# Layer-1 FFN head and final-norm tail: reordered operand twist, second FFN pair computed directly, final norm split in two stages, engine reassignment

A Trainium2 kernel in Tile, reviewed for correctness before it was run.

## The reference

~~~python
import math
import jax, jax.numpy as jnp
from jax import lax
import numpy as np
D_MODEL = 1024
BATCH = 1
SEQ = 1024
DEPTH = 2
N_MIXERS = 2
N_META = 16
POOL_WINDOWS = (2, 4, 8, 16)
N_POOL_GROUPS = len(POOL_WINDOWS)
POOL_GC = D_MODEL // N_POOL_GROUPS
HEAD_DIM = 64
N_HEADS = D_MODEL // (2 * HEAD_DIM)
V_DIM = 2 * HEAD_DIM
Q_BLOCK = 128
N_BUCKETS = 32
MAX_DISTANCE = 128
D_FF = ((8 * D_MODEL + 3 * 256 - 1) // (3 * 256)) * 256
N_POOL_LAYERS = (DEPTH + 1) // 2
N_ATTN_LAYERS = DEPTH // 2
RMS_EPS = 1e-6
NEG_INF = -1e30
kernel_name = "hybrid_pool_diffattn_swiglu"
def rms_norm(x, g):
    xf = x.astype(jnp.float32)
    y = xf * lax.rsqrt(jnp.mean(xf * xf, axis=-1, keepdims=True) + RMS_EPS)
    return (y * g.astype(jnp.float32)).astype(x.dtype)
def pool_mixer(h, w_groups, scale):
    B, L, D = h.shape
    hf = h.astype(jnp.float32)
    c0 = jnp.concatenate([jnp.zeros((B, 1, D), jnp.float32), jnp.cumsum(hf, axis=1)], axis=1)
    t = jnp.arange(L)
    outs = []
    for g, w in enumerate(POOL_WINDOWS):
        sl = slice(g * POOL_GC, (g + 1) * POOL_GC)
        cg = c0[:, :, sl]
        lead = jnp.concatenate([jnp.zeros((B, w - 1, POOL_GC), jnp.float32), cg[:, : L + 1 - w]], axis=1)
        cnt = jnp.minimum(t + 1, w).astype(jnp.float32)[None, :, None]
        pooled = (cg[:, 1:] - lead) / cnt - hf[:, :, sl]
        outs.append(pooled.astype(h.dtype) @ w_groups[g])
    return jnp.concatenate(outs, axis=-1) * scale
def t5_causal_bucket(rel):
    n = jnp.maximum(rel, 0)
    max_exact = N_BUCKETS // 2
    nf = jnp.maximum(n, max_exact).astype(jnp.float32)
    large = max_exact + (jnp.log(nf / max_exact) / math.log(MAX_DISTANCE / max_exact)
                         * (N_BUCKETS - max_exact)).astype(jnp.int32)
    large = jnp.minimum(large, N_BUCKETS - 1)
    return jnp.where(n < max_exact, n, large)
def diff_attention(h, w_qkv, w_o, lq1, lk1, lq2, lk2, subln_g, rel_bias, lambda_init):
    B, L, D = h.shape
    Lp = ((L + Q_BLOCK - 1) // Q_BLOCK) * Q_BLOCK
    pad = ((0, 0), (0, Lp - L), (0, 0))
    qkv = h @ w_qkv
    q, k, v = jnp.split(qkv, 3, axis=-1)
    q = jnp.pad(q, pad).reshape(B, Lp, N_HEADS, 2, HEAD_DIM).transpose(0, 2, 3, 1, 4)
    k = jnp.pad(k, pad).reshape(B, Lp, N_HEADS, 2, HEAD_DIM).transpose(0, 2, 3, 1, 4)
    v = jnp.pad(v, pad).reshape(B, Lp, N_HEADS, V_DIM).transpose(0, 2, 1, 3).astype(jnp.float32)
    lam = (jnp.exp(jnp.sum(lq1.astype(jnp.float32) * lk1.astype(jnp.float32)))
           - jnp.exp(jnp.sum(lq2.astype(jnp.float32) * lk2.astype(jnp.float32))) + lambda_init)
    scale = 1.0 / math.sqrt(HEAD_DIM)
    kpos = jnp.arange(Lp)
    def block(i):
        q0 = i * Q_BLOCK
        qb = lax.dynamic_slice_in_dim(q, q0, Q_BLOCK, axis=3)
        rel = (q0 + jnp.arange(Q_BLOCK))[:, None] - kpos[None, :]
        bias = rel_bias[t5_causal_bucket(rel)].astype(jnp.float32).transpose(2, 0, 1)
        s = jnp.einsum('bhmqd,bhmkd->bhmqk', qb, k).astype(jnp.float32) * scale + bias[None, :, None]
        s = jnp.where(rel >= 0, s, NEG_INF)
        p = jax.nn.softmax(s, axis=-1)
        a = p[:, :, 0] - lam * p[:, :, 1]
        return jnp.einsum('bhqk,bhkv->bhqv', a, v)
    o = lax.map(block, jnp.arange(Lp // Q_BLOCK))
    o = o.transpose(1, 0, 3, 2, 4).reshape(B, Lp, N_HEADS, V_DIM)[:, :L]
    o = rms_norm(o, subln_g) * (1.0 - lambda_init)
    return o.reshape(B, L, D).astype(h.dtype) @ w_o
def swiglu(h, w_gate, w_up, w_down):
    return (jax.nn.silu(h @ w_gate) * (h @ w_up)) @ w_down
def setup_inputs(seed: int = 0) -> dict:
    key = jax.random.key(seed)
    ks = jax.random.split(key, 20)
    f32 = jnp.float32
    nrm = lambda k, s, sc: jax.random.normal(k, s, f32) * sc
    D, F = D_MODEL, D_FF
    return {
        "x": nrm(ks[0], (BATCH, SEQ, D), 1.0),
        "meta_tokens": nrm(ks[1], (N_META, D), 1.0),
        "rel_bias": nrm(ks[2], (N_BUCKETS, N_HEADS), 0.5),
        "mix_norm_g": 1.0 + nrm(ks[3], (DEPTH, D), 0.05),
        "ffn_norm_g": 1.0 + nrm(ks[4], (DEPTH, D), 0.05),
        "pool_w": nrm(ks[5], (N_POOL_LAYERS, N_POOL_GROUPS, POOL_GC, POOL_GC), POOL_GC ** -0.5),
        "pool_scale": 1.0 + nrm(ks[6], (N_POOL_LAYERS, D), 0.1),
        "attn_w_qkv": nrm(ks[7], (N_ATTN_LAYERS, D, 3 * D), D ** -0.5),
        "attn_w_o": nrm(ks[8], (N_ATTN_LAYERS, D, D), D ** -0.5),
        "lambda_q1": nrm(ks[9], (N_ATTN_LAYERS, HEAD_DIM), 0.1),
        "lambda_k1": nrm(ks[10], (N_ATTN_LAYERS, HEAD_DIM), 0.1),
        "lambda_q2": nrm(ks[11], (N_ATTN_LAYERS, HEAD_DIM), 0.1),
        "lambda_k2": nrm(ks[12], (N_ATTN_LAYERS, HEAD_DIM), 0.1),
        "subln_g": 1.0 + nrm(ks[13], (N_ATTN_LAYERS, V_DIM), 0.05),
        "ffn_w_gate": nrm(ks[14], (DEPTH, D, F), D ** -0.5),
        "ffn_w_up": nrm(ks[15], (DEPTH, D, F), D ** -0.5),
        "ffn_w_down": nrm(ks[16], (DEPTH, F, D), F ** -0.5),
        "final_norm_g": 1.0 + nrm(ks[17], (D,), 0.05),
    }
def reference(x, meta_tokens, rel_bias, mix_norm_g, ffn_norm_g, pool_w, pool_scale,
              attn_w_qkv, attn_w_o, lambda_q1, lambda_k1, lambda_q2, lambda_k2, subln_g,
              ffn_w_gate, ffn_w_up, ffn_w_down, final_norm_g):
    B = x.shape[0]
    meta = jnp.broadcast_to(meta_tokens.astype(x.dtype)[None], (B, N_META, D_MODEL))
    h = jnp.concatenate([meta, x], axis=1)
    for i in range(DEPTH):
        hn = rms_norm(h, mix_norm_g[i])
        j = i // N_MIXERS
        if i % N_MIXERS == 0:
            h = h + pool_mixer(hn, pool_w[j], pool_scale[j])
        else:
            lambda_init = 0.8 - 0.6 * math.exp(-0.3 * i)
            h = h + diff_attention(hn, attn_w_qkv[j], attn_w_o[j], lambda_q1[j], lambda_k1[j],
                                   lambda_q2[j], lambda_k2[j], subln_g[j], rel_bias, lambda_init)
        h = h + swiglu(rms_norm(h, ffn_norm_g[i]), ffn_w_gate[i], ffn_w_up[i], ffn_w_down[i])
    h = rms_norm(h, final_norm_g)
    return h[:, N_META:]
_drawn_inputs = setup_inputs
def setup_inputs(seed=0):
    import zlib
    import numpy as np
    out = dict(_drawn_inputs(seed))
    spreads = {}
    factors = {}
    for name, (base, spread) in spreads.items():
        noise = np.random.default_rng([zlib.crc32(name.encode()), seed]).standard_normal(out[name].shape)
        drawn = base * np.exp(spread * noise) if base else spread * noise
        out[name] = __import__('jax').numpy.asarray(drawn.astype(out[name].dtype))
    for name, factor in factors.items():
        out[name] = (out[name] * factor).astype(out[name].dtype)
    return out
~~~

## The kernel before

This version passed the check below.

Parts that the change does not touch are left out, as marked.

~~~python
import math
from contextlib import ExitStack, nullcontext
import numpy as np
import concourse.bass as bass
import concourse.tile as tile
from concourse import mybir
F32 = mybir.dt.float32
F32R = mybir.dt.float32r
AF = mybir.ActivationFunctionType
ALU = mybir.AluOpType
AX = mybir.AxisListType
P = 128
D = 1024
KT = D // P
N_META = 16
SEQ = 1024
L = SEQ + N_META
F = 2816
FT = F // P
NH = 8
HD = 64
WC = (348, 348, 344)
C0 = (0, 348, 696)
NCH = 3
WMAX = 348
XW = 384
HALO = 16
BANDW = P + HALO
ZPAD = 164
NWARM = 12
HOLD = 5
START = "s0 s2 m0 s4 t1 m1 h1 g00 q0 s6 l1 t0 q1 g01 m2 h0 m3 o p1 a0 q2 q3 a1 a2 l0 p0 t2 n g10 g11 x h2 r l2 p2"
FINLAG = (0, 14, 7)
LASTPOOL = 3
PAIRS = {1: 0, 3: 2, 5: 4, 7: 6}
OUTS = ({0: 0, 2: 1, 4: 3, 6: 5, 7: 7}, PAIRS, PAIRS)
JOB = 6
NPRE = 3
EARLY = 4
HALF = 512
OFF1 = {1: 0, 2: 512, 0: 768}
W1 = {1: 512, 2: 256, 0: 256}
NT = 6
NRING = 5
PLAN = [1, 0, 1, 2, 1, 0, 2, 13]
PLANB = [4, 3, 2, 6, 0, 3, 2, 1]
# ... lines 47 to 50 left out
KB = 116
NKB = 9
NBUCK = 32
MAXDIST = 128
EPS = 1e-6
NEG = -1e30
LAMBDA_INIT = 0.8 - 0.6 * math.exp(-0.3 * 1)
BW = 240
NU = BW + P - 1
VCOLS = {"mix0": 0, "ffn0": 8, "mix1": 16, "ffn1": 24, "fin": 32, "pscale": 40, "subg": 48}
PACE = {1: (1, 0.75, 1, 1, 0.7), 2: (4, 1, 1, 1.5, 0.7)}
ORD = {getattr(mybir.EngineType, n) for n in ("PE","Activation","DVE","Pool",)}
def kblocks(n):
    return [(b, min(KB, L - b * KB)) for b in range(-(-n // KB))]
def drain(*gens):
    gens = list(gens)
    while gens:
        for g in list(gens):
            if next(g, gens) is gens:
                gens.remove(g)
def fill(gen, n):
    for _ in range(n):
        next(gen, None)
def weave(main, side):
    debt = 0.0
    for lead in side:
        debt += lead or 0.0
        while debt >= 1.0:
            next(main, None)
            debt -= 1.0
def seq(*gens):
    for g in gens:
        yield from g
class Trunk:
    def __init__(self, ctx, tc, ap):
        self.ctx, self.tc, self.nc, self.ap = ctx, tc, tc.nc, ap
        nc = self.nc
        self.const = ctx.enter_context(tc.tile_pool(name="const", bufs=1))
        self.xnp = ctx.enter_context(tc.tile_pool(name="xnp", bufs=6))
        self.wk = ctx.enter_context(ExitStack())
        self.wp = self.wk.enter_context(tc.tile_pool(name="wp", bufs=4))
        self.keep = self.wk.enter_context(tc.tile_pool(name="keep", bufs=1))
        self.tw = WMAX
        self.nd = 0
        self.psA = ctx.enter_context(tc.tile_pool(name="psA", bufs=2, space=bass.MemoryType.PSUM))
        self.psB = ctx.enter_context(tc.tile_pool(name="psB", bufs=4, space=bass.MemoryType.PSUM))
        c = self.const
        self.ident = c.tile([P, P], F32, name="ident")
        self.ones = c.tile([P, P], F32, name="ones")
        self.vec = c.tile([P, 49], F32, name="vec")
        self.eps = c.tile([P, 1], F32, name="eps")
        self.flip = c.tile([P, P], F32, name="flip")
# ... lines 103 to 105 left out
        self.pre = {0: {"w": {}}}
    def gcol(self, nm, k):
        o = VCOLS[nm] + k
        return self.vec[:, o : o + 1]
    def psb(self, nm):
        return self.psB.tile([P, 512], F32, tag="b", name=nm)
    def psa(self, nm):
        return self.psA.tile([P, 2, 512], F32, tag="a", name=nm)
    def slot(self, i, dt, nm):
        return self.keep.tile([P, 3 * WMAX], dt, tag=f"d{i}", name=nm)
    def small(self, dt, nm):
        return self.keep.tile([P, WMAX], dt, tag="ah", bufs=7, name=nm)
    def fetch_w(self, src, pool, nm, tag, raw=None):
        if raw is None:
            raw = self.wp.tile([P, D], F32, tag="raw", bufs=2, name=f"raw_{nm}")
        self.nc.sync.dma_start(raw, src)
        return raw, pool, nm, tag
    def split_w(self, raw, pool, nm, tag, eng=None, pieces=1):
        nc = self.nc
        eng = eng or nc.vector
        if pool is self.keep:
            wh, wl = (self.slot(2 * self.nd + i, F32R, f"{nm}_{s}")[:, :D] for i, s in enumerate("hl"))
            self.nd = (self.nd + 1) % 4
        else:
            wh = pool.tile([P, D], F32R, tag=f"{tag}h", name=f"{nm}_h")
            wl = pool.tile([P, D], F32R, tag=f"{tag}l", name=f"{nm}_l")
        nc.scalar.copy(wh, raw)
        step = D // pieces
        for o in range(0, D, step):
            sl = slice(o, o + step)
            eng.tensor_tensor(wl[:, sl], raw[:, sl], wh[:, sl].bitcast(F32), op=ALU.subtract)
        return wh, wl
    def load_w(self, src, pool, nm, tag, eng=None, pieces=1):
        return self.split_w(*self.fetch_w(src, pool, nm, tag), eng, pieces)
    def mm3(self, out, w, x, first, last, skip=False):
        nc = self.nc
        wh, wl = w
        xh, xl = x
        nc.tensor.matmul(out, wh, xh, start=first, stop=False, skip_group_check=skip)
        nc.tensor.matmul(out, wh, xl, start=False, stop=False, skip_group_check=skip)
        nc.tensor.matmul(out, wl, xh, start=False, stop=last, skip_group_check=skip)
    def rstd_gen(self, out, h, a, b, nm, lag=9, wide=False, ys=None):
        nc = self.nc
        w = b - a
        acc = self.tp.tile([P, self.tw], F32, tag="acc", bufs=3, name=f"acc_{nm}")
        terms = [acc]
        if ys:
            nc.scalar.activation(self.warm, next(ys)[:, 0:1].bitcast(F32), AF.Sqrt, bias=self.eps, scale=0.0)
        late = []
        for k in range(KT):
            if ys:
                next(ys)
                if late:
                    late.pop()()
            sq = self.tp.tile([P, self.tw], F32, tag="sq", bufs=4, name=f"sq_{nm}_{k}")
            nc.scalar.activation(sq[:, :w], h[:, k, a:b], AF.Square)
            if ys and k == LASTPOOL + 1:
                acc = self.tp.tile([P, self.tw], F32, tag="acc", bufs=3, name=f"acc2_{nm}")
                terms.append(acc)
                n = 0
            elif ys and k == KT - 1:
                terms.append(sq)
            elif k:
                eng = nc.vector if (ys and k > LASTPOOL) or (w > WMAX and k % 2) else nc.gpsimd
                def add(eng=eng, acc=acc, x=(acc if n else prev), sq=sq):
                    eng.tensor_tensor(acc[:, :w], x[:, :w], sq[:, :w], op=ALU.add)
                if ys and eng is nc.vector:
                    late.append(add)
                else:
# ... lines 175 to 178 left out
            prev = sq
        for _ in range(lag):
            yield
        yield from self.rstd_tail(out, terms, w, nm, wide)
    def stat_mm(self, ps, t, w, i):
        blk = [(j, min(KB, w - j)) for j in range(0, w, KB)]
        for j, (o, n) in enumerate(blk):
            c = i * len(blk) + j
            self.nc.tensor.matmul(ps[:n, c : c + 1], t[:, o : o + n], self.ones[:, 0:1], start=True, stop=True)
    def rstd_tail(self, out, terms, w, nm, wide=False, ps=None):
        nc = self.nc
        acc = terms[0]
        if wide:
            pair = self.psa(f"msr_{nm}")
        given = ps is not None
        if not given:
            ps = pair[:, 0, :] if wide else self.psb(f"ms_{nm}")
        blk = [(j, min(KB, w - j)) for j in range(0, w, KB)]
        ncol, nt = len(blk), len(terms)
        rows = min(n for _, n in blk)
        st = self.tp.tile([P, 3, 5], F32, tag="st", bufs=2, name=f"st_{nm}")
        for i, t in enumerate(terms):
            if not given:
                self.stat_mm(ps, t, w, i)
        parts = [(0, ncol, KB)] if rows == KB else [(0, ncol - 1, KB), (ncol - 1, ncol, rows)]
        for c0, c1, n in parts:
            src = ps[:n, c0:c1]
            if nt > 1:
                src = st[:n, 2, c0:c1]
                nc.vector.tensor_reduce(src, ps[:n, : nt * ncol].rearrange("p (i j) -> p j i", j=ncol)[:, c0:c1, :], op=ALU.add, axis=AX.X)
            nc.scalar.activation(st[:n, 0, c0:c1], src, AF.Sqrt, bias=self.eps[:n], scale=1.0 / D)
            nc.vector.reciprocal(st[:n, 1, c0:c1], st[:n, 0, c0:c1])
        yield
        pr = pair[:, 1, :] if wide else self.psb(f"mr_{nm}")
        for j, (o, n) in enumerate(blk):
            nc.tensor.matmul(pr[:, o : o + n], st[:n, 1, j : j + 1].to_broadcast([n, P]), self.ident[:n, :n], start=True, stop=True)
        nc.scalar.copy(acc[:, :w], pr[:, :w])
        out[nm] = acc
    def rstd(self, h, a, b, nm, lag=0):
        out = {}
        drain(self.rstd_gen(out, h, a, b, nm, lag))
        return out[nm]
    def norm_gen(self, out, h, c, a, b, g, nm, lag=9, npool=3, acc=None, wide=False, ps=None):
# ... lines 222 to 227 left out
        xh = self.xnp.tile([P, KT, XW], F32R, tag="xx", name=f"xh_{nm}")
        xl = self.xnp.tile([P, KT, XW], F32R, tag="xx", name=f"xl_{nm}")
        for k in range(KT):
            t = self.tp.tile([P, WMAX], F32, tag="xt", bufs=3, name=f"xt_{nm}_{k}")
# ... lines 232 to 236 left out
        out[c] = (xh, xl)
    def norm_split(self, h, c, a, b, g, nm, lag=9, npool=3):
        out = {}
        drain(self.norm_gen(out, h, c, a, b, g, nm, lag, npool))
        return out[c]
    def new_h(self, nm, cs=range(NCH)):
        pools = (self.keep, self.keep, self.hp2)
        return [pools[c].tile([P, KT, WMAX], F32, tag=f"h{c}", name=f"h{c}_{nm}") for c in cs]
    def open_ffn_pools(self, ctx):
        tc = self.tc
        self.fp = ctx.enter_context(tc.tile_pool(name="fp", bufs=7, reuse_waits="tile"))
        self.tp = ctx.enter_context(tc.tile_pool(name="tp", bufs=2, reuse_waits="tile"))
        self.hp2 = ctx.enter_context(tc.tile_pool(name="hp2", bufs=1, reuse_waits="tile"))
    def band_setup(self, mx, raw):
        nc = self.nc
        zero = self.tp.tile([P, WMAX], F32, tag="xt", bufs=3, name="zero")[:, :ZPAD]
        self.bt = mx.tile([P, ZPAD + 4 * (BANDW + ZPAD)], F32R, name="bt")
        self.bdl = mx.tile([P, 4, HALO], F32R, name="bdl")
# ... lines 255 to 263 left out
        for g in range(4):
            d = raw[g // 2][:, 2 * BANDW + (g % 2) * HALO : 2 * BANDW + (g % 2) * HALO + HALO]
            nm = f"bt0_{g}"
            t = self.fp.tile([P, WMAX], F32R, tag="al", name=nm) if g % 2 else self.small(F32R, nm)
# ... lines 268 to 271 left out
    def tok_tile(self, c):
        n = WC[c] + (HALO if c else 0)
        return self.xnp.tile([P, 3, D], F32, tag="xx", name=f"tr_{c}"), [min(P, n - P * j) for j in range(3)]
# ... lines 275 to 283 left out
    def tok_tools(self, c, raw, rows):
        nc = self.nc
        xh = self.xnp.tile([P, 3, D], F32R, tag="xx", name=f"th_{c}")
        xl = self.xnp.tile([P, 3, D], F32R, tag="xx", name=f"tl_{c}")
        st = [self.tp.tile([P, 3], F32, tag="tst", bufs=6, name=f"tst_{c}_{j}") for j in range(3)]
        def stat(j):
# ... lines 290 to 292 left out
            nc.vector.reciprocal(st[j][:r, 2:3], st[j][:r, 1:2])
        def hi(j, eng):
            r = rows[j]
            rs = st[j][:r, 2:3]
# ... lines 297 to 321 left out
    def pool_split(self, c, ps, ks, pp):
        nc = self.nc
        w = WC[c]
        for k in ks:
            ph = self.small(F32R, f"ph_{c}_{k}")
            nc.scalar.activation(ph[:, :w], ps[k][:, :w], AF.Copy, scale=self.gcol("mix0", k))
            pl = self.fp.tile([P, WMAX], F32R, tag="al", name=f"pl_{c}_{k}")
# ... lines 329 to 341 left out
    def start(self, mx, tok, raw_band, pw, pre, nxt, load_rest):
# ... lines 343 to 378 left out
        acc = self.tp.tile([P, WMAX], F32, tag="acc", bufs=3, name="acc_f00")
        terms = [acc]
        pp, sqs = {}, {}
        def split(*ks):
            self.pool_split(0, ps, ks, pp)
        def mixed(g):
            for m in (2 * g, 2 * g + 1):
                self.pool_out(0, m, [pp[2 * g], pp[2 * g + 1]], pw)
        def square(g):
            for m in (2 * g, 2 * g + 1):
                sq = sqs[m] = self.tp.tile([P, WMAX], F32, tag="sq", bufs=4, name=f"sq_f00_{m}")
# ... lines 390 to 411 left out
        V, S, G = nc.vector, nc.scalar, nc.gpsimd
# ... lines 413 to 432 left out
    def mix_gen(self, c, tok, pw, terms, lead, rate, given):
# ... lines 434 to 449 left out
        def square(g):
            for m in (2 * g, 2 * g + 1):
                sq = self.tp.tile([P, WMAX], F32, tag="sq", bufs=4, name=f"sq_f0{c}_{m}")
# ... lines 453 to 470 left out
    def ffn(self, l, xn, rng, done, head=None, hook=None, tailhook=None, nf=2, pre=None, begin=None, cs=range(NCH)):
# ... lines 472 to 474 left out
        def phase_a(f, c, g, u, by_k=False):
# ... lines 476 to 485 left out
            st = self.tp.tile([P, WMAX], F32, tag="silu", bufs=3, name=f"s_{l}_{f}_{c}")
# ... lines 487 to 490 left out
            al = self.fp.tile([P, WMAX], F32R, tag="al", name=f"al_{l}_{f}_{c}")
# ... lines 492 to 494 left out
        def phase_b(j, fs, c, ms=range(KT)):
# ... lines 496 to 498 left out
            for m in ms:
# ... lines 500 to 504 left out
                yield
        def load_gu(f, eng=None):
            return (
                self.load_w(ap["gate"][l * FT + f], self.wp, f"g{l}_{f}", "w", eng),
                self.load_w(ap["up"][l * FT + f], self.wp, f"u{l}_{f}", "w", eng),
            )
        def load_d(f, eng=None):
            down[f] = self.load_w(ap["down"][l * FT + f], self.keep, f"d{l}_{f}", "d", eng)
        for j, fs in enumerate(chunks):
# ... lines 514 to 559 left out
    def ring0(self, nm):
        self.nring = getattr(self, "nring", -1) + 1
        tag = ("wl", "raw", "wl")[self.nring % 3]
        if tag == "raw":
            return self.wp.tile([P, D], F32R, tag="raw", bufs=2, name=nm)
        return self.wp.tile([P, D], F32R, tag=tag, name=nm)
# ... lines 566 to 570 left out
    def raw0(self, src, nm):
        t = self.wp.tile([P, D], F32, tag="wh", name=nm)
        self.nc.sync.dma_start(t, src)
        return t
    def t0(self, nm):
# ... lines 576 to 578 left out
        return self.tp.tile([P, WMAX], F32, tag=tag, bufs=4 if tag == "sq" else 3, name=nm)
    def twist0(self, xn):
        V = self.nc.vector
# ... lines 582 to 584 left out
        T = self.T0 = {(n, hl, k): row((n - 1) * 8 + hl * 4 + k) for n in (1, 2, 3) for hl in range(2) for k in range(4)}
        for k in range(4):
            for hl in range(2):
                T[4, hl, k] = xn[1][hl][:, k, :WMAX]
        def part(j, i, k):
            return [xn[j][hl][:, 4 * i + k, :WMAX].bitcast(F32) for hl in range(2)]
        def pair(n, k):
            return [T[n, hl, k] for hl in range(2)]
        def diff(nm, a, b, op=ALU.subtract):
            d, e = self.t0(f"{nm}d"), self.t0(f"{nm}e")
            V.tensor_tensor(d, a[0], b[0], op=op)
            V.tensor_tensor(e, a[1], b[1], op=op)
            V.tensor_tensor(d, d, e, op=ALU.add)
            return d
        def more(nm, a, b, op):
            d = self.t0(f"{nm}d")
            V.tensor_tensor(d, a[0], b, op=op)
# ... lines 602 to 624 left out
    def wino0(self, p, nm, src, xn, use):
        nc, ap = self.nc, self.ap
        V, G = nc.vector, nc.gpsimd
# ... lines 628 to 636 left out
        A = {(i + 1, k + 1): raw[i][:, k * HALF : k * HALF + HALF] for i in range(2) for k in range(2)}
        w2 = WC[2]
        xw = self.psa(f"xw_{nm}0_{p}")
        X, W = (xw[:, i, :WMAX] for i in range(2))
# ... lines 641 to 660 left out
        Y = bank("y0")[:, :WMAX]
# ... lines 662 to 678 left out
        Z = bank("z0")[:, :WMAX]
# ... lines 680 to 695 left out
    def up0(self, p, xn, s, acts):
        nc = self.nc
        def use(i, j, t):
# ... lines 699 to 701 left out
            al = self.fp.tile([P, WMAX], F32R, tag="al", name=f"al0_{p}_{i}_{j}")[:, : WC[j]]
# ... lines 703 to 721 left out
    def setup_bias(self):
# ... lines 723 to 725 left out
        self.lam = c.tile([P, 1], F32, name="lam")
        self.subg = c.tile([P, 1], F32, name="subg")
        with tc.tile_pool(name="su", bufs=1) as su:
            rb = su.tile([NBUCK + 1, NH], F32, name="rb")
            oh = su.tile([NBUCK + 1, NU + 1], F32, name="oh")
# ... lines 731 to 735 left out
            vs = su.tile([NH, NU + 1], F32, name="vs")
            nc.vector.tensor_copy(vs, ps[:NH, : NU + 1])
            nc.sync.dma_start(self.vdram, vs)
            lv = su.tile([P, 4, HD], F32, name="lv")
            for i in range(4):
                nc.sync.dma_start(lv[:, i, :], ap["lam"][i : i + 1, :].to_broadcast([P, HD]))
            pr = su.tile([P, 2, HD], F32, name="pr")
            nc.vector.tensor_tensor(pr[:, 0, :], lv[:, 0, :], lv[:, 1, :], op=ALU.mult)
            nc.vector.tensor_tensor(pr[:, 1, :], lv[:, 2, :], lv[:, 3, :], op=ALU.mult)
            sm = su.tile([P, 2], F32, name="sm")
            nc.vector.tensor_reduce(sm, pr, op=ALU.add, axis=AX.X)
            ex = su.tile([P, 2], F32, name="ex")
            nc.scalar.activation(ex, sm, AF.Exp)
            nc.vector.scalar_tensor_tensor(self.lam, ex[:, 0:1], LAMBDA_INIT, ex[:, 1:2], op0=ALU.add, op1=ALU.subtract)
            nc.vector.tensor_scalar(self.subg, self.gcol("subg", 0), 1.0 - LAMBDA_INIT, None, op0=ALU.mult)
    def load_bias(self, h, s):
        raw = self.small(F32, f"braw_{h}")[:, :BW]
# ... lines 753 to 759 left out
    def attn_prep(self, h):
        s = self.pre.pop(h, {"w": {}})
        pl = self.ap_pool
        def new(i, n):
            nm = f"qk{i}_{h}"
            t = pl.tile([P, L], F32R, tag=f"qk{i}", name=nm) if h % 2 else self.slot(i, F32R, nm)
# ... lines 766 to 771 left out
        v = self.keep.tile([P, KT, WMAX], F32R, tag=f"h{c}", name=f"vhl_{h}").rearrange("p k n -> p (k n)")
        s["vhl"] = v[:KB, : NKB * 2 * P].rearrange("p (b n) -> p b n", n=2 * P)
        return s
    def proj_w(self, h, s, wi):
        if wi not in s["w"]:
            s["w"][wi] = self.load_w(self.ap["wqkv"][wi * NH + h], self.wp, f"w{wi}_{h}", "w", self.nc.gpsimd if h else None, 4)
    def proj_step(self, h, s, xn, step):
        nc, ap = self.nc, self.ap
        wi, c = divmod(step, NCH)
        wt = s["w"][wi]
        if c == 1 and wi < 2:
            self.proj_w(h, s, wi + 1)
        a = N_META if (wi == 0 and c == 0) else 0
        b = WC[c]
        xh, xl = xn[c]
        ps = self.psb(f"pj_{h}_{wi}_{c}")
        for k in range(KT):
            ww = [t[:, k * P : k * P + P] for t in wt]
# ... lines 790 to 793 left out
        half = [slice(HD * m, HD * m + HD) for m in range(2)]
        if wi == 0:
            o -= N_META
            sc = HD ** -0.5
            for m in range(2):
                own, oth = half[m], half[1 - m]
                q = s["qs", m]
                nc.scalar.activation(q[own, o : o + w], ps[own, :w], AF.Copy, scale=sc)
                nc.vector.scalar_tensor_tensor(q[oth, o : o + w], ps[own, :w], sc, q[own, o : o + w].bitcast(F32), op0=ALU.mult, op1=ALU.subtract)
        elif wi == 1:
            for m in range(2):
                own, oth = half[m], half[1 - m]
# ... lines 806 to 840 left out
    def scores(self, h, s, i):
# ... lines 842 to 875 left out
        st6 = self.sp.tile([P, 6], F32, tag="st6", name=f"st6_{h}_{i}")
        negm, ssum, rs = (st6[:, 2 * z : 2 * z + 2] for z in range(3))
        E = [None, None]
# ... lines 879 to 882 left out
        for m in (1, 0):
# ... lines 884 to 888 left out
            if k0:
                nm2 = self.sp.tile([P, 2], F32, tag="nm2", bufs=2, name=f"nm2_{h}_{m}")
# ... lines 891 to 897 left out
            if k0:
                s2 = self.sp.tile([P, 1], F32, tag="s2", bufs=2, name=f"s2_{h}_{m}")
# ... lines 900 to 912 left out
    def flip_a(self, h, i, a):
# ... lines 914 to 916 left out
        ah = self.ap_pool.tile([KB, NKB, P], F32R, tag="ath", bufs=1, name=f"ath_{h}_{i}")
        al = self.ap_pool.tile([KB, NKB, P], F32R, tag="atl", bufs=1, name=f"atl_{h}_{i}")
# ... lines 919 to 929 left out
    def attend(self, h, s, i, aa, o8, ssq):
# ... lines 931 to 943 left out
        part = self.sp.tile([P, 2 * P], F32, tag="part", bufs=1, name=f"part_{h}_{i}")
# ... lines 945 to 947 left out
    def finish_head(self, h, o8, ssq):
        nc = self.nc
        st = self.sp.tile([P, 8], F32, tag="ost", bufs=2, name=f"ost_{h}")
        nc.scalar.activation(st, ssq, AF.Sqrt, bias=self.eps, scale=1.0 / (2 * HD))
        r8 = self.sp.tile([P, 8], F32, tag="r8", bufs=2, name=f"r8_{h}")
# ... lines 953 to 955 left out
    def store_head(self, h, o8, ox, rng):
        nc = self.nc
        for j in range(2):
# ... lines 959 to 962 left out
            if ox is None:
                pair = [self.ap_pool.tile([P, 512], F32R, tag="oo", bufs=2, name=f"oo{i}_{h}_{j}") for i in range(2)]
# ... lines 965 to 974 left out
    def new8(self, nm):
        a = [self.xnp.tile([P, 3, D], F32R, tag="xx", name=f"{nm}_{hl}").rearrange("p a b -> p (a b)") for hl in range(2)]
        return a, []
    def rest8(self, t, nm):
        t[1].append(self.xnp.tile([P, 3, D], F32R, tag="xx", name=f"{nm}_2").rearrange("p a b -> p (a b)"))
# ... lines 980 to 1012 left out
    def attention(self, xn, rng):
        tc = self.tc
        self.odram = tc.dram_tile((NH, 2, P, SEQ), F32, name="odram")
        with tc.tile_pool(name="att", bufs=1, reuse_waits="tile") as apool, tc.tile_pool(name="att_s", bufs=4, reuse_waits="tile") as sp:
            self.ap_pool, self.sp = apool, sp
            self.qz = [[apool.tile([P, P], F32R, tag=f"qz{j}{m}", name=f"qz{j}{m}") for m in range(2)] for j in range(2)]
# ... lines 1019 to 1032 left out
            for h in range(NH):
# ... lines 1034 to 1051 left out
                o8 = apool.tile([P, 8, P], F32, tag="o8", bufs=2, name=f"o8_{h}")
                ssq = sp.tile([P, 8], F32, tag="ssq", bufs=2, name=f"ssq_{h}")
# ... lines 1054 to 1097 left out
        return ox, ws, part
    def wo_part(self, ms, ox, ws, part):
        for n, m in enumerate(ms):
            if n % 2 == 0:
                pair = self.psa(f"wop_{m}")
            ps = part[m] = pair[:, n % 2, :]
            for k in range(NH - 1):
                ww = [t[:, k * P : k * P + P] for t in ws[m]]
                self.mm3(ps, ww, [self.part8(ox, hl, k) for hl in range(2)], k == 0, False)
    def wo_gen(self, ms, ox, ws, part):
        nc = self.nc
        h = self.hh[1]
# ... lines 1110 to 1131 left out
    def tt(self, nm, dt=F32):
        return self.tmp.tile([P, HALF], dt, tag="t", name=nm)
    def norm_half(self, j, g, nm, out):
# ... lines 1135 to 1147 left out
        st = self.tmp.tile([P, 2, 4], F32, tag="st", bufs=2, name=f"st_{nm}")
# ... lines 1149 to 1163 left out
        for k in range(KT):
            t = self.tt(f"xt_{nm}_{k}")
            nc.vector.scalar_tensor_tensor(t, h[:, k, :], self.gcol(g, k), r, op0=ALU.mult, op1=ALU.mult)
            xh, xl = (self.part8(x, hl, k) for hl in range(2))
            nc.scalar.copy(xh, t)
            eng = nc.gpsimd if k % 2 else nc.vector
            eng.tensor_tensor(xl, t, xh.bitcast(F32), op=ALU.subtract)
            yield
    def split(self, src, hi, lo, eng=None):
        self.nc.scalar.copy(hi, src)
        (eng or self.nc.vector).tensor_tensor(lo, src, hi.bitcast(F32), op=ALU.subtract)
    def unit(self, src, nm, pool=None, tag="u", eng=None, f2=False):
        t = (pool or self.ring).tile([P, 2, HALF], F32R, tag=tag, name=nm)
        hi, lo = t[:, 0, :], t[:, 1, :]
        if f2:
            self.split(src, *(v.rearrange("p (f n) -> p f n", f=2) for v in (hi, lo)), eng)
        else:
            self.split(src, hi, lo, eng)
        return hi, lo
    def raw2(self, srcs, nm):
        t = self.rawp.tile([P, 2, D], F32, tag="raw", name=nm)
        for i, src in enumerate(srcs):
            self.nc.sync.dma_start(t[:, i, :], src)
        return t
    def twist_gen(self, x):
        nc = self.nc
        V, G = nc.vector, nc.gpsimd
        def part(j, i, hl, k):
            return self.part8(x[j], hl, 4 * i + k).bitcast(F32)
        def diff(nm, a, b, op=ALU.subtract):
            d, e = self.tt(f"{nm}d"), self.tt(f"{nm}e")
            V.tensor_tensor(d, a[0], b[0], op=op)
            G.tensor_tensor(e, a[1], b[1], op=op)
            V.tensor_tensor(d, d, e, op=ALU.add)
            return d
        def less(nm, a, b):
            d = self.tt(f"{nm}d")
            V.tensor_tensor(d, a[0], b, op=ALU.subtract)
            V.tensor_tensor(d, d, a[1], op=ALU.add)
            return d
        tq = {(n, hl): self.tq.tile([P, 4, HALF], F32R, tag=f"T{n}{hl}", name=f"T{n}{hl}") for n, hl in ((3, 1), (2, 0), (2, 1), (1, 0), (1, 1))}
        self.T = {}
        for k in range(4):
# ... lines 1207 to 1210 left out
            self.T[3, 0, k] = x[k // 2][1][0][:, o : o + HALF]
        def pair(n, k):
            return [self.T[n, hl, k] for hl in range(2)]
        for k in range(4):
            b11, b12, b21, b22 = ([part(j, i, hl, k) for hl in range(2)] for i in range(2) for j in range(2))
            t3 = diff(f"t3_{k}", b22, b12)
            self.split(t3, *pair(3, k), G)
            t1 = diff(f"t1_{k}", b12, b11)
            self.split(t1, *pair(1, k), G)
            t2 = less(f"t2_{k}", b22, t1)
            self.split(t2, *pair(2, k), G)
            yield
        yield True
        for k in range(4):
            t4 = diff(f"t4_{k}", [part(0, 1, hl, k) for hl in range(2)], [t.bitcast(F32) for t in pair(2, k)])
            self.split(t4, *pair(4, k), G if k % 2 else V)
            yield
        yield True
        for k in range(4):
            b12 = diff(f"b12_{k}", [part(0, 0, hl, k) for hl in range(2)], [t.bitcast(F32) for t in pair(1, k)], ALU.add)
            self.split(b12, *pair(4, k), G)
    def acts1(self, ps, f, lo, w, s, ah, al):
        nc = self.nc
        st = self.tt(f"s1_{f}_{lo}")
        nc.scalar.activation(st[:, :w], ps[:, 0, :w], AF.Silu)
        nc.vector.tensor_tensor(st[:, :w], ps[:, 1, :w], st[:, :w], op=ALU.mult)
        self.split(st[:, :w], ah[:, s, lo : lo + w], al[:, s, lo : lo + w])
    def plain_up(self, f, x, lo, w, gu, s, a):
        j, o = divmod(lo, HALF)
        ps = self.psa(f"gu1_{f}_{lo}")
        for i in range(2 * KT):
            g, k = i % 2, i // 2
            ww = [t[:, (k % 4) * P : (k % 4) * P + P] for t in gu[g][k // 4]]
            self.mm3(ps[:, g, :w], ww, [self.part8(x[j], hl, k)[:, o : o + w] for hl in range(2)], k == 0, k == KT - 1)
            if i % 2:
                yield
        self.acts1(ps, f, lo, w, s, *a)
    def gu_units(self, f, nm, late=None):
        ap = self.ap
        raw = self.raw2([ap["gate"][FT + f], ap["up"][FT + f]], f"raw_{nm}")
        return [[self.unit(raw[:, g, i * HALF : i * HALF + HALF], f"{nm}_{g}{i}", *((late, f"e{g}{i}") if late and g + i else ())) for i in range(2)] for g in range(2)]
    def wino(self, p, nm, src, x, use):
        nc, ap = self.nc, self.ap
        V, G = nc.vector, nc.gpsimd
        held = {}
        def hold(i, j, b):
            if nm == "u" and i == j == 1:
                t = self.actp.tile([P, HALF], F32, tag="ex", name=f"c{nm}_{p}_{i}{j}")
# ... lines 1259 to 1267 left out
        A = {(i + 1, k + 1): raw[:, i, k * HALF : k * HALF + HALF] for i in range(2) for k in range(2)}
        S = dict(enumerate(self.z, 1))
        def sub(o, a, b, op=ALU.subtract):
            G.tensor_tensor(S[o], a, b, op=op)
        xw = self.psa(f"xw_{nm}_{p}")
        X, W = xw[:, 0, :], xw[:, 1, :]
# ... lines 1274 to 1286 left out
        Y = self.psb(f"y2_{nm}_{p}")
# ... lines 1288 to 1302 left out
        Z = self.psb(f"y3_{nm}_{p}")
# ... lines 1304 to 1310 left out
    def new_a(self, p):
        return [self.actp.tile([P, 2, 2 * HALF], F32R, tag=f"a{i}", name=f"a{i}_{p}") for i in "hl"]
# ... lines 1313 to 1330 left out
    def down_add(self, m, lo, w, ps):
        h = self.H[:, m, lo : lo + w]
        self.nc.vector.tensor_tensor(h, h, ps, op=ALU.add)
    def down_gen(self, p, a):
        raw = self.down_raw(p)
        for q in range(4):
            u = self.down_unit(p, raw, q)
            for e in range(2):
# ... lines 1339 to 1343 left out
                yield
    def down_chunk(self, p, us, a, lo, w):
        for m in range(KT):
            ps = self.psb(f"yd_{p}_{m}_{lo}")[:, :w]
            self.down_mm(ps, us[m // 2], m % 2, a, lo, w, (0, 1), True, True)
            self.down_add(m, lo, w, ps)
            yield
    def down_last(self, p, us, a, lo, w):
        ps = [self.psa(f"yd_{p}_0_{lo}")[:, 0, :w]] + [self.psb(f"yd_{p}_{m}_{lo}")[:, :w] for m in range(1, 5)]
        for m in range(5):
            self.down_mm(ps[m], us[m // 2], m % 2, a, lo, w, (0,), True, False)
        yield a[0][:, 1, lo:]
        for m in range(KT):
            if m > 4:
                ps.append(self.psb(f"yd_{p}_{m}_{lo}")[:, :w])
                self.down_mm(ps[m], us[m // 2], m % 2, a, lo, w, (0,), True, False)
            self.down_mm(ps[m], us[m // 2], m % 2, a, lo, w, (1,), False, True)
            self.down_add(m, lo, w, ps[m])
            yield
    def final(self, c, ys=None):
        nc, ap = self.nc, self.ap
        w, o = W1[c], OFF1[c]
        h = self.H[:, :, o : o + w]
        ro = {}
        for n, _ in enumerate(self.rstd_gen(ro, h, 0, w, f"fin{c}", FINLAG[c], c == 1, ys)):
            if ys:
                for k in (1, 4, 6):
                    nc.scalar.activation(h[:, k, :], h[:, k, :], AF.Copy, scale=self.gcol("fin", k))
            yield
        r = ro[f"fin{c}"]
        yield
        pk = (1, 4, 6) if ys else (1, 4)
        for k in range(KT):
            hk = h[:, k, :]
            if k in pk:
                if not ys:
                    nc.scalar.activation(hk, hk, AF.Copy, scale=self.gcol("fin", k))
                nc.gpsimd.tensor_tensor(hk, hk, r[:, :w], op=ALU.mult)
            else:
                nc.vector.scalar_tensor_tensor(hk, hk, self.gcol("fin", k), r[:, :w], op0=ALU.mult, op1=ALU.mult)
            yield
            if k in OUTS[c]:
                k0 = OUTS[c][k]
                nc.sync.dma_start(ap["out"].rearrange("(k p) n -> p k n", p=P)[:, k0 : k + 1, o : o + w], h[:, k0 : k + 1, :])
    def layer1(self, ox, ws, part):
        nc, tc, ap = self.nc, self.tc, self.ap
        NP = FT // 2
        with ExitStack() as right, ExitStack() as left:
            with tc.using_default_side("right"):
                hp = right.enter_context(tc.tile_pool(name="hp", bufs=1, reuse_waits="tile"))
                self.tmp = right.enter_context(tc.tile_pool(name="tmp", bufs=NT, reuse_waits="tile"))
            self.H = H = hp.tile([P, KT, 2 * HALF], F32, name="H")
# ... lines 1396 to 1400 left out
            for i in range(2):
                t = self.keep.tile([P, KT, WMAX], F32R, tag=f"h{i}", name=f"wor_{i}").rearrange("p k n -> p (k n)")
                raw = self.wp.tile([P, D], F32, tag="raw", bufs=2, name=f"raw_wor_{i}")
                nc.sync.dma_start(raw, ap["wo2"][i])
                self.split(raw, t[:, :D], t[:, D : 2 * D])
                wr.append((t[:, :D], t[:, D : 2 * D]))
            for m in range(4):
                ws[m] = self.load_w(ap["wo"][m], self.keep, f"wo_{m}", "d")
            drain(self.wo_last(ox[0], wr))
            n0 = self.norm_half(0, "ffn1", "f10", x)
            drain(self.wo_gen(list(range(4, KT)) + list(range(4)), ox[1], ws, part), n0)
            self.wk.close()
            self.rawp = left.enter_context(tc.tile_pool(name="rawp", bufs=2, reuse_waits="tile"))
            self.ring = left.enter_context(tc.tile_pool(name="ring", bufs=NRING, reuse_waits="tile"))
            self.actp = left.enter_context(tc.tile_pool(name="actp", bufs=1, reuse_waits="tile"))
            self.z = [self.actp.tile([P, HALF], F32, tag=f"z{i}", name=f"z{i}") for i in range(4)]
            a = self.new_a(0)
            n1 = self.norm_half(1, "ffn1", "f11", x)
            gu = {}
            def plain(j, s):
                if s not in gu:
                    gu[s] = self.gu_units(s, f"c{s}{j}")
                yield from self.plain_up(s, x, j * HALF, HALF, gu[s], s, a)
            drain(seq(plain(0, 0), plain(0, 1)), n1)
            del gu[0]
            tqx = ExitStack()
            self.tq = tqx.enter_context(tc.tile_pool(name="tq", bufs=1, reuse_waits="tile"))
            tw = self.twist_gen(x)
            drain(plain(1, 1))
            next(tw)
            drain(plain(1, 0))
            next(tw)
            dg = self.down_gen(0, a)
            while not next(tw):
                fill(dg, 2)
            while not next(tw):
                fill(dg, 1)
            drain(dg)
            for p in range(1, NP - 1):
                s = {}
                drain(self.gate_gen(p, x, s))
                if p > 1:
                    drain(self.down_gen(p - 1, a))
                a = self.new_a(p)
                drain(self.up_gen(p, x, s, a))
            p = NP - 1
            drain(tw)
            tqx.close()
            late = left.enter_context(tc.tile_pool(name="late", bufs=1, reuse_waits="tile"))
            self.tp = left.enter_context(tc.tile_pool(name="tpl", bufs=2, reuse_waits="tile"))
            self.tw = HALF
            prev, a = a, self.new_a(p)
            gu = [self.gu_units(2 * p, "e0"), None]
            aa = lambda s, c: self.plain_up(2 * p + s, x, OFF1[c], W1[c], gu[s], s, a)
            down = self.down_gen(p - 1, prev)
            drain(aa(0, 1))
            drain(down)
            drain(aa(0, 2))
            drain(aa(0, 0))
            gu[1] = self.gu_units(2 * p + 1, "e1", late)
            raw = self.down_raw(p)
            us = [self.down_unit(p, raw, q, late, f"d{q}") for q in range(4)]
            drain(aa(1, 1))
            drain(self.down_chunk(p, us, a, OFF1[1], W1[1]))
            drain(seq(aa(1, 2), self.down_chunk(p, us, a, OFF1[2], W1[2])), self.final(1))
            drain(aa(1, 0), self.final(2))
            with tc.manual_schedule(engines=ORD):
                drain(self.final(0, self.down_last(p, us, a, OFF1[0], W1[0])))
    def run(self):
        nc, tc, ap = self.nc, self.tc, self.ap
        full = [(0, w) for w in WC]
        tail = [(N_META, WC[0]), (0, WC[1]), (0, WC[2])]
        self.hdram = hdram = tc.dram_tile((P, KT, L), F32, name="hdram")
        with ExitStack() as fctx:
# ... lines 1475 to 1480 left out
            warm = self.warm = self.const.tile([P, 1], F32, name="warm")
            nc.scalar.activation(warm, self.eps, AF.Sqrt)
            mctx = ExitStack()
            mx = mctx.enter_context(tc.tile_pool(name="mx", bufs=1, reuse_waits="tile"))
# ... lines 1485 to 1488 left out
            for j in range(2):
                t = self.tp.tile([P, WMAX], F32, tag="silu", bufs=3, name=f"raw_band{j}")
# ... lines 1491 to 1494 left out
            pw = [self.fetch_w(ap["pw"][j], self.keep, f"pw{j}", "d") for j in range(2)]
            pre = {"gu": {}, "d": {}}
            def fetch_gu(f, sides=(0, 1)):
                if f not in pre["gu"]:
                    pre["gu"][f] = [], self.new_h("w", (2 - f,))[0].rearrange("p k n -> p (k n)")
                jobs, stage = pre["gu"][f]
# ... lines 1501 to 1525 left out
            def head(c):
                w = WC[c]
                acc = self.tp.tile([P, WMAX], F32, tag="acc", bufs=3, name=f"acc_f0{c}")
# ... lines 1529 to 1591 left out
def kernel(**inputs):
# ... lines 1593 to 1625 left out
    for name, a in arrs.items():
        arrays[f"in_{name}_dram"] = a
        ap[name] = nc.dram_tensor(f"in_{name}_dram", a.shape, mybir.dt.from_np(a.dtype), kind="ExternalInput").ap()
    ap["out"] = nc.dram_tensor("out_0_dram", (D, SEQ), F32, kind="ExternalOutput").ap()
# ... lines 1630 to 1634 left out
~~~

## The change

The change keeps the tensor engine fed while layer 1 prepares its Winograd operands. It spreads the twist in small steps over plain gate/up matmuls, computes pair 1 (f = 2, 3) directly, and moves twist arithmetic from GpSimd to VectorE. At the end of the kernel, the final norm becomes `final_rstd` and `final_out`. The scaling and stores of column chunks 1 and 2 then fill VectorE gaps while the last down projection accumulates chunk 0. One layer-1 projection weight split also moves to GpSimd.

~~~diff
--- before.py
+++ after.py
@@ -143,9 +143,9 @@
         xh, xl = x
         nc.tensor.matmul(out, wh, xh, start=first, stop=False, skip_group_check=skip)
         nc.tensor.matmul(out, wh, xl, start=False, stop=False, skip_group_check=skip)
         nc.tensor.matmul(out, wl, xh, start=False, stop=last, skip_group_check=skip)
-    def rstd_gen(self, out, h, a, b, nm, lag=9, wide=False, ys=None):
+    def rstd_gen(self, out, h, a, b, nm, lag=9, wide=False, ys=None, extra=None):
         nc = self.nc
         w = b - a
         acc = self.tp.tile([P, self.tw], F32, tag="acc", bufs=3, name=f"acc_{nm}")
         terms = [acc]
@@ -154,8 +154,9 @@
         late = []
         for k in range(KT):
             if ys:
                 next(ys)
+                next(extra)
                 if late:
                     late.pop()()
             sq = self.tp.tile([P, self.tw], F32, tag="sq", bufs=4, name=f"sq_{nm}_{k}")
             nc.scalar.activation(sq[:, :w], h[:, k, a:b], AF.Square)
@@ -178,8 +179,10 @@
                 n = 0
             prev = sq
         for _ in range(lag):
             yield
+        if ys:
+            drain(extra)
         yield from self.rstd_tail(out, terms, w, nm, wide)
     def stat_mm(self, ps, t, w, i):
         blk = [(j, min(KB, w - j)) for j in range(0, w, KB)]
         for j, (o, n) in enumerate(blk):
@@ -773,9 +776,9 @@
         s["vhl"] = v[:KB, : NKB * 2 * P].rearrange("p (b n) -> p b n", n=2 * P)
         return s
     def proj_w(self, h, s, wi):
         if wi not in s["w"]:
-            s["w"][wi] = self.load_w(self.ap["wqkv"][wi * NH + h], self.wp, f"w{wi}_{h}", "w", self.nc.gpsimd if h else None, 4)
+            s["w"][wi] = self.load_w(self.ap["wqkv"][wi * NH + h], self.wp, f"w{wi}_{h}", "w", self.nc.gpsimd if h or wi == 2 else None, 4)
     def proj_step(self, h, s, xn, step):
         nc, ap = self.nc, self.ap
         wi, c = divmod(step, NCH)
         wt = s["w"][wi]
@@ -1189,17 +1192,17 @@
         nc = self.nc
         V, G = nc.vector, nc.gpsimd
         def part(j, i, hl, k):
             return self.part8(x[j], hl, 4 * i + k).bitcast(F32)
-        def diff(nm, a, b, op=ALU.subtract):
+        def diff(nm, a, b, op=ALU.subtract, eng=V):
             d, e = self.tt(f"{nm}d"), self.tt(f"{nm}e")
             V.tensor_tensor(d, a[0], b[0], op=op)
-            G.tensor_tensor(e, a[1], b[1], op=op)
+            eng.tensor_tensor(e, a[1], b[1], op=op)
             V.tensor_tensor(d, d, e, op=ALU.add)
             return d
-        def less(nm, a, b):
+        def more(nm, a, b):
             d = self.tt(f"{nm}d")
-            V.tensor_tensor(d, a[0], b, op=ALU.subtract)
+            V.tensor_tensor(d, a[0], b, op=ALU.add)
             V.tensor_tensor(d, d, a[1], op=ALU.add)
             return d
         tq = {(n, hl): self.tq.tile([P, 4, HALF], F32R, tag=f"T{n}{hl}", name=f"T{n}{hl}") for n, hl in ((3, 1), (2, 0), (2, 1), (1, 0), (1, 1))}
         self.T = {}
@@ -1213,22 +1216,24 @@
             return [self.T[n, hl, k] for hl in range(2)]
         for k in range(4):
             b11, b12, b21, b22 = ([part(j, i, hl, k) for hl in range(2)] for i in range(2) for j in range(2))
             t3 = diff(f"t3_{k}", b22, b12)
-            self.split(t3, *pair(3, k), G)
+            self.split(t3, *pair(3, k))
+            yield
+            t2 = more(f"t2_{k}", b11, t3)
+            self.split(t2, *pair(2, k))
+            yield
             t1 = diff(f"t1_{k}", b12, b11)
-            self.split(t1, *pair(1, k), G)
-            t2 = less(f"t2_{k}", b22, t1)
-            self.split(t2, *pair(2, k), G)
+            self.split(t1, *pair(1, k))
             yield
         yield True
         for k in range(4):
             t4 = diff(f"t4_{k}", [part(0, 1, hl, k) for hl in range(2)], [t.bitcast(F32) for t in pair(2, k)])
-            self.split(t4, *pair(4, k), G if k % 2 else V)
+            self.split(t4, *pair(4, k))
             yield
         yield True
         for k in range(4):
-            b12 = diff(f"b12_{k}", [part(0, 0, hl, k) for hl in range(2)], [t.bitcast(F32) for t in pair(1, k)], ALU.add)
+            b12 = diff(f"b12_{k}", [part(0, 0, hl, k) for hl in range(2)], [t.bitcast(F32) for t in pair(1, k)], ALU.add, G)
             self.split(b12, *pair(4, k), G)
     def acts1(self, ps, f, lo, w, s, ah, al):
         nc = self.nc
         st = self.tt(f"s1_{f}_{lo}")
@@ -1359,33 +1364,32 @@
                 self.down_mm(ps[m], us[m // 2], m % 2, a, lo, w, (0,), True, False)
             self.down_mm(ps[m], us[m // 2], m % 2, a, lo, w, (1,), False, True)
             self.down_add(m, lo, w, ps[m])
             yield
-    def final(self, c, ys=None):
+    def final_rstd(self, c, ro, ys=None, extra=None):
+        nc = self.nc
+        w, o = W1[c], OFF1[c]
+        h = self.H[:, :, o : o + w]
+        for _ in self.rstd_gen(ro, h, 0, w, f"fin{c}", FINLAG[c], c == 1, ys, extra):
+            if ys:
+                for k in (1, 4, 6):
+                    nc.scalar.activation(h[:, k, :], h[:, k, :], AF.Copy, scale=self.gcol("fin", k))
+            yield
+    def final_out(self, c, ro, pk=()):
         nc, ap = self.nc, self.ap
         w, o = W1[c], OFF1[c]
         h = self.H[:, :, o : o + w]
-        ro = {}
-        for n, _ in enumerate(self.rstd_gen(ro, h, 0, w, f"fin{c}", FINLAG[c], c == 1, ys)):
-            if ys:
-                for k in (1, 4, 6):
-                    nc.scalar.activation(h[:, k, :], h[:, k, :], AF.Copy, scale=self.gcol("fin", k))
-            yield
         r = ro[f"fin{c}"]
-        yield
-        pk = (1, 4, 6) if ys else (1, 4)
         for k in range(KT):
             hk = h[:, k, :]
             if k in pk:
-                if not ys:
-                    nc.scalar.activation(hk, hk, AF.Copy, scale=self.gcol("fin", k))
                 nc.gpsimd.tensor_tensor(hk, hk, r[:, :w], op=ALU.mult)
             else:
                 nc.vector.scalar_tensor_tensor(hk, hk, self.gcol("fin", k), r[:, :w], op0=ALU.mult, op1=ALU.mult)
-            yield
             if k in OUTS[c]:
                 k0 = OUTS[c][k]
                 nc.sync.dma_start(ap["out"].rearrange("(k p) n -> p k n", p=P)[:, k0 : k + 1, o : o + w], h[:, k0 : k + 1, :])
+            yield
     def layer1(self, ox, ws, part):
         nc, tc, ap = self.nc, self.tc, self.ap
         NP = FT // 2
         with ExitStack() as right, ExitStack() as left:
@@ -1416,32 +1420,35 @@
             self.z = [self.actp.tile([P, HALF], F32, tag=f"z{i}", name=f"z{i}") for i in range(4)]
             a = self.new_a(0)
             n1 = self.norm_half(1, "ffn1", "f11", x)
             gu = {}
-            def plain(j, s):
-                if s not in gu:
-                    gu[s] = self.gu_units(s, f"c{s}{j}")
-                yield from self.plain_up(s, x, j * HALF, HALF, gu[s], s, a)
+            def plain(j, f):
+                if f not in gu:
+                    gu[f] = self.gu_units(f, f"c{f}{j}")
+                yield from self.plain_up(f, x, j * HALF, HALF, gu[f], f % 2, a)
+            def paced(gen, side, step):
+                for n, _ in enumerate(gen):
+                    if n % step == step - 1 and side:
+                        if next(side[0], True):
+                            side.clear()
             drain(seq(plain(0, 0), plain(0, 1)), n1)
             del gu[0]
             tqx = ExitStack()
             self.tq = tqx.enter_context(tc.tile_pool(name="tq", bufs=1, reuse_waits="tile"))
             tw = self.twist_gen(x)
-            drain(plain(1, 1))
-            next(tw)
-            drain(plain(1, 0))
-            next(tw)
-            dg = self.down_gen(0, a)
-            while not next(tw):
-                fill(dg, 2)
-            while not next(tw):
-                fill(dg, 1)
-            drain(dg)
-            for p in range(1, NP - 1):
+            paced(seq(plain(1, 1), plain(1, 0)), [tw], 4)
+            paced(self.down_gen(0, a), [tw], 2)
+            a = self.new_a(1)
+            one = [tw]
+            paced(seq(plain(1, 2), plain(1, 3)), one, 4)
+            while one and not next(tw):
+                pass
+            del gu[2]
+            paced(seq(plain(0, 3), plain(0, 2)), [tw], 3)
+            for p in range(2, NP - 1):
                 s = {}
                 drain(self.gate_gen(p, x, s))
-                if p > 1:
-                    drain(self.down_gen(p - 1, a))
+                drain(self.down_gen(p - 1, a))
                 a = self.new_a(p)
                 drain(self.up_gen(p, x, s, a))
             p = NP - 1
             drain(tw)
@@ -1461,12 +1468,21 @@
             raw = self.down_raw(p)
             us = [self.down_unit(p, raw, q, late, f"d{q}") for q in range(4)]
             drain(aa(1, 1))
             drain(self.down_chunk(p, us, a, OFF1[1], W1[1]))
-            drain(seq(aa(1, 2), self.down_chunk(p, us, a, OFF1[2], W1[2])), self.final(1))
-            drain(aa(1, 0), self.final(2))
+            ro = {}
+            drain(seq(aa(1, 2), self.down_chunk(p, us, a, OFF1[2], W1[2])), self.final_rstd(1, ro))
+            o1 = self.final_out(1, ro)
+            tail = self.final_rstd(2, ro)
+            for n, _ in enumerate(aa(1, 0)):
+                next(tail, None)
+                if n % 2:
+                    next(o1)
+            drain(tail)
+            extra = seq(o1, self.final_out(2, ro))
             with tc.manual_schedule(engines=ORD):
-                drain(self.final(0, self.down_last(p, us, a, OFF1[0], W1[0])))
+                drain(self.final_rstd(0, ro, self.down_last(p, us, a, OFF1[0], W1[0]), extra))
+                drain(self.final_out(0, ro, (1, 4, 6)))
     def run(self):
         nc, tc, ap = self.nc, self.tc, self.ap
         full = [(0, w) for w in WC]
         tail = [(N_META, WC[0]), (0, WC[1]), (0, WC[2])]
~~~

## The check

The check is the build for the chip, then a run in the instruction-level simulator with its race detector on. The run must end, and the outputs must be finite and agree with the reference within bounds. The ways it can end:

A. it passes
B. a data race: two accesses to the same memory (SBUF, PSUM or DRAM) that nothing orders, a PSUM bank conflict among them
C. a semaphore race: a wait that different increments can meet, or an increment or clear that is not ordered with a wait and can change what the wait sees
D. deadlock or hang: instructions wait on each other for ever, whether the build finds the cycle, the simulator stops, or the run times out
E. NaN or inf turns up in an output or on the way
F. wrong values: finite, but they differ from the reference by more than the check allows
G. a read of memory that was never written or still holds another tile's data, or an access out of bounds
H. the build refuses the kernel: no space, an operand or instruction that the hardware rules do not allow, or a check of the builder such as low-precision accumulation
I. the chip stops the program with an error

## The review, before the run

**Twist against plain matmuls (highest risk).** `twist_gen` restores `b12` into `pair(4, k)`, so T4 occupies the storage of b12, the first four k-blocks of `x[1]`. The assignment itself is not shown. No `plain(1, ...)` may be emitted after the first T4 write.
- The generator now yields 12 times with None, then True (13th). Four T4 yields follow (14 to 17), then True (18th).
- `plain_up` yields 8 times, so `paced(seq(plain(1, 1), plain(1, 0)), [tw], 4)` advances it 4 times.
- `down_gen` yields 8 times (4 q by 2 e). With step 2 it advances to 8.
- `plain(1, 2), plain(1, 3)` advances to 12. `while one and not next(tw)` takes the 13th and stops.
- Every `plain(1, ...)` is now emitted. `plain(0, 3), plain(0, 2)` reads only `x[0]`. Step 3 fires at n = 2, 5, 8, 11, 14, which is yields 14 to 18.
- `drain(tw)` still restores b12 before the last pair reads `x` plainly.

**Algebra.** Old t2 = b22 − (b12 − b11). New t2 = b11 + (b22 − b12). These are equal, with similar rounding. The restore passes `ALU.add, G` in the right positions.

**`tmp` slots (6).** `t3d` lives across one yield. At worst `t3e`, one `s1_` tile and `t2d` come between, so 4 of 6 slots are used.

**Activation tile and pair 1.** The closure `plain` reads `a` when it runs. `down_gen(0, a)` is bound to the old tile, and `a = self.new_a(1)` precedes `plain(1, 2)`. All readers of the single `ah`/`al` buffers are emitted before the new writes. `f % 2` maps f = 2, 3 to s = 0, 1. The loop starts at p = 2 and issues `down_gen(1, a)` there, so no pair is lost or doubled.

**Ring (5 slots).** Each `gu_units` call takes four units. `gu[3]` stays live through `plain(0, 3)`. `del gu[2]` forces a reload only for `plain(0, 2)`. This repeats the existing pattern for f = 0, 1.

**`acc` slots (3), the least trusted place.** Four tiles are requested: fin1, fin2, fin0 and `acc2_fin0`. `acc2_fin0` reuses the slot of fin1, which `o1` still reads.
- `aa(1, 0)` yields 8 times, so `next(o1)` runs 4 times (k = 0..3).
- Inside `rstd_gen`, `next(extra)` at k = 0..3 emits o1's k = 4..7.
- `acc2` is created at k = 4. Its first write is the deferred DVE add that `late.pop()()` emits at k = 6.
- The last read of fin1 therefore precedes it, and both are on DVE in program order under `manual_schedule`. No slot cycle forms.
- The dict `ro` keeps a Python reference, but release follows accessors. The existing `gu` dict already holds more units than the ring has slots.

**Generator exhaustion.** `extra` has 4 + 8 = 12 yields left. The loop takes 8 and `drain(extra)` takes the rest, so no StopIteration occurs. `ro["fin1"]` and `ro["fin2"]` are filled by the earlier drains.

**PSUM.** The wide `msr_fin1` pair and fin2's two `psB` tiles are copied out by instructions emitted before `down_last`. Its one `psA` tile and four `psB` tiles then fit. Later `psB` tiles follow the `down_add` of m = 1..3, as before.

**Final values.** Chunks 1 and 2 use `pk=()`, so all eight rows apply gain and r in one VectorE operation. Chunk 0 scales rows 1, 4, 6 on ScalarE once, at the single yield of `rstd_tail` with lag 0. `final_out(0, ro, (1, 4, 6))` multiplies those rows by r only. The squares come earlier. Each store still follows its rows, and `OUTS` covers all eight.

**Engine moves.** The Trainium skill's PSUM page says GpSimd cannot touch PSUM. The moved projection split has only SBUF operands, and heads above 0 already use that path. Tile supplies the semaphores.

**Not visible.** The gate/up layout is assumed uniform in f. Indexing by `FT + f` for both the first and the last pair supports this.

Chances: A 92%, B 1%, C 0.5%, D 3%, E 0.5%, F 1.5%, G 0.5%, H 0.5%, I 0.5%.

Forecast: A

## The result

The version passed the check. It also gave the right result on a Trainium2 chip.

## An earlier try

An earlier version of this change deadlocked:

~~~text
DeadlockException: Deadlock detected!
Tile acc2_fin0_19868 (needed by I-19890, InstTensorTensor from kernel.py::172) is waiting for a slot of tag 'acc' of pool 'tpl' (bufs=3); all of that tag's slots are held by acc_fin0_19806, acc_fin1_19554, acc_fin2_19713.
If the tiles on a line above must be live at the same time, raise bufs= for their tag or give some of them another tag.
  line 1646, in kernel: with tile.TileContext(nc, schedule_with_timeline_sim=True) as tc, ExitStack() as ctx:
~~~

From that version to this one:

~~~diff
--- before.py
+++ after.py
@@ -1472,19 +1472,19 @@
             ro = {}
             drain(seq(aa(1, 2), self.down_chunk(p, us, a, OFF1[2], W1[2])), self.final_rstd(1, ro))
             o1 = self.final_out(1, ro)
             tail = self.final_rstd(2, ro)
             for n, _ in enumerate(aa(1, 0)):
                 next(tail, None)
                 if n % 2:
                     next(o1)
             drain(tail)
-            extra = seq(self.final_out(2, ro), o1)
+            extra = seq(o1, self.final_out(2, ro))
             with tc.manual_schedule(engines=ORD):
                 drain(self.final_rstd(0, ro, self.down_last(p, us, a, OFF1[0], W1[0]), extra))
                 drain(self.final_out(0, ro, (1, 4, 6)))
     def run(self):
         nc, tc, ap = self.nc, self.tc, self.ap
         full = [(0, w) for w in WC]
         tail = [(N_META, WC[0]), (0, WC[1]), (0, WC[2])]
         self.hdram = hdram = tc.dram_tile((P, KT, L), F32, name="hdram")
         with ExitStack() as fctx:
~~~

## Why

**The `acc` slots at the end.** Tag `acc` has `bufs=3`, and the tail asks for four tiles in code order: `acc_fin1`, `acc_fin2`, `acc_fin0` and `acc2_fin0`. The fourth can be written only after one of the first three has had its last reader.

Of these, `acc_fin0` is still needed in `rstd_tail` and in `final_out(0, ...)`, and `acc_fin2` is read by `final_out(2, ro)`. Only `acc_fin1` can free a slot, and its last readers are the eight rows of `o1`, all on VectorE because `pk=()`.

`aa(1, 0)` yields eight times, and `if n % 2:` runs `next(o1)` four times, which emits rows 0 to 3. Inside `rstd_gen`, `next(extra)` at k = 0 to 3 emits rows 4 to 7. `acc2` is created at k = 4. Its first add is deferred at k = 5 and emitted by `late.pop()()` at k = 6, after the calls to `next(ys)` and `next(extra)`. The last read of `acc_fin1` therefore stands three trips ahead of the waiting write in the VectorE order that `manual_schedule` fixes.

The earlier try differs only in `extra = seq(self.final_out(2, ro), o1)`. By k = 6 seven steps of `extra` had been taken, all rows 0 to 6 of chunk 2. In code order the waiter, `acc2_fin0`'s first add, came next. Row 7 of chunk 2 followed at k = 7, then rows 4 to 7 of `o1` in `drain(extra)`, then the readers of `acc_fin0` in `rstd_tail`. The waiter needed a slot whose remaining readers stood behind it.

The builder named that write ("kernel.py::172", the `eng.tensor_tensor(acc[:, :w], ...)` line by count) and listed `acc_fin0`, `acc_fin1` and `acc_fin2` as holders. One swapped argument separates that deadlock from this pass.

**The twist over `x[1]`.** The restore `self.split(b12, *pair(4, k), G)` implies that T4 shares storage with b12. Every `plain(1, ...)` must therefore be emitted before T4.
- The three `paced` calls before the T4 phase advance `tw` 4, 4 and 4 times, the first three-part phase having 12 plain yields.
- `while one and not next(tw)` takes the True.
- `plain(0, 3), plain(0, 2)` with step 3 takes five more steps, the four T4 blocks and the next True.

A step of 6 there would advance only twice and leave T4 blocks 2 and 3 unwritten until `drain(tw)`, so the Winograd products would use b12 instead: wrong values (not run).

**Ring units.** Two `gu_units` sets need eight units, and the ring has five. `del gu[2]` makes `plain(0, 2)` reload. Without it, writes of `gu[3]` would wait for a reader of `gu[2]` that comes later in code, which should deadlock (not run).

**Activations.** `a = self.new_a(1)` stands after `down_gen(0, a)` and before `plain(1, 2)`, so the single `a` buffers see all old readers first. The loop then starts at p = 2 and issues `down_gen(1, a)`.

**Values.** New t2 = b11 + (b22 − b12) equals, up to rounding, old b22 − (b12 − b11). Rows 1, 4 and 6 of chunk 0 get their gain once, because `FINLAG` is 0 for that chunk and `rstd_tail` yields once. A lag of 1 would apply it twice (not run).

**Not settled.** The runs do not isolate the twist order, the ring or the engine moves; only the order in `extra` has a failing counterpart. Whether the change gains time is not shown. The assignment of T4's storage is left out above.

## On a chip

The version also gave the right result on a Trainium2 chip, so correctness was seen there, but nothing shown gives its time or the number of runs. The Trainium skill's PSUM page says that colliding accesses to one bank and quadrant raise an error, with reads mostly returning wrong data; here the waits that prevent this come from Tile, not from hand-written semaphores in the changed code.

## The review in hindsight

The forecast was right, and it rested on the right place. The review named the `acc` slots as "the least trusted place", counted four tiles against three slots, and settled it with "The last read of fin1 therefore precedes it, and both are on DVE in program order under `manual_schedule`." The earlier try shows that this is exactly the condition that fails when `extra` is ordered the other way.

The deferred add was the step most easily missed. The review took the first write of `acc2` at k = 6, where `late.pop()()` emits it, and not at k = 4, where the tile is requested. It also counted the four `next(o1)` calls inside `aa(1, 0)`, without which the four remaining rows would not be known.

The yield counts of the twist (12 plain steps, then True, then five) also hold on a recount. No real flaw stands out.

## What to carry to other kernels

When generators interleave work under a fixed engine order, list the tiles of each tag in order of first write and find, for the one beyond `bufs`, which earlier tile has its last reader emitted before that write. Count to the instruction that first writes the tile, deferred closures included, not to the `tile()` call. The order of arguments in a chain such as `seq(o1, self.final_out(2, ro))` can decide between a pass and a deadlock found at build.
